# Dilated attention, mLSTM and gated feed-forward layers over 512 tokens

A Trainium2 kernel in Tile, and a series of changes to it. Each change is traced through the code, then its result is given.

The kernel carries a 512 by 1024 residual through an attention layer, a feed-forward layer, an mLSTM layer and a second feed-forward layer. Except in `gates`, each projection streams weight chunks through `wraw`, splits weights and activations into high and low `F32R` parts, and sums three products per 128-row block in PSUM banks of tags `acc`, `s`, `o` and `t` (3, 2, 2 and 1 slots). Every chunk of `project`, `project_tokens` and `ffn_in` ends in `advance()`, which counts a tick and traces the deferred functions that are due, sorted by tick and then by registration. In the mLSTM layer these are `sums`, `exponents`, `stack`, `weights`, `numerators` and `outputs`, so that head work is traced between projection chunks. Data dependences and slot releases are tracked for every tile, while `run` and `fenced` add order edges among TensorE instructions only.

## The inputs

The reference program's inputs, by name, type and shape:

~~~text
x: float32 [1, 512, 1024]
positions: int32 [1, 512]
attn_norm: float32 [1, 1024]
attn_w_in: float32 [1, 1024, 9216]
attn_w_out: float32 [1, 1024, 1024]
mlstm_norm: float32 [1, 1024]
mlstm_w_in: float32 [1, 1024, 3088]
mlstm_conv_w: float32 [1, 4, 1024]
mlstm_conv_b: float32 [1, 1024]
mlstm_ig_bias: float32 [1, 8]
mlstm_fg_bias: float32 [1, 8]
mlstm_head_gain: float32 [1, 1024]
mlstm_w_out: float32 [1, 1024, 1024]
ffn_norm: float32 [2, 1024]
ffn_w_in: float32 [2, 1024, 5632]
ffn_w_out: float32 [2, 2816, 1024]
final_norm: float32 [1024]
~~~

## The kernel

This version passes the check below. Parts that the changes do not touch are left out, as marked.

~~~python
import itertools
import math
from contextlib import ExitStack, nullcontext
import numpy as np
import concourse.bass as bass
import concourse.tile as tile
from concourse import mybir
from concourse._compat import with_exitstack
F32 = mybir.dt.float32
F32R = mybir.dt.float32r
I32 = mybir.dt.int32
AF = mybir.ActivationFunctionType
ALU = mybir.AluOpType
AX = mybir.AxisListType
P = 128
SEQ = 512
D = 1024
KC = D // P
TB = SEQ // P
HEADS = 8
D_FF = 2816
FC = D_FF // P
EPS = 1e-6
NEG = -1e30
QK_SCALE = 128.0 ** -0.5
TWO_PI = 2.0 * math.pi
ROUND = 1.5 * 2.0 ** 23
C1 = 6.28125
C2 = float(np.float32(np.uint32(np.float32(TWO_PI - C1).view(np.uint32) & 0xFFFFF000).view(np.float32)))
C3 = float(np.float32(TWO_PI - C1 - C2))
RUN_AT = (2, 3, 5, 10)
LAST_AT = (2, 4)
STACK_AT = (9, 11, 14, 16)
HEAD_AT = ((9, 11, 13), (10, 13, 15), (12, 15, 17), (13, 16, 18), (15, 18, 19), (16, 19, 21), (18, 21, 22), (19, 21, 23))
W_BUFS = 3
SPLITS = [(0, 0), (0, 1), (1, 0)]
K_ID, K_MB, K_INV, K_SGN, K_MT, K_MA, K_M1, K_M2, K_G, K_END = (
    0, 128, 132, 133, 134, 262, 518, 646, 774, 902)
def shape_constants():
# ... lines 40 to 52 left out
    c[:, K_INV] = np.tile(inv, 8)
# ... lines 54 to 60 left out
):
# ... lines 62 to 64 left out
    def pool(stack, name, **kw):
        return stack.enter_context(tc.tile_pool(name=name, bufs=1, **kw))
    cp = pool(ctx, "const")
    xp = pool(ctx, "act")
    wp = pool(ctx, "w")
    ps = pool(ctx, "psum", space=bass.MemoryType.PSUM)
    cst = cp.tile([P, K_MA], F32, name="cst")
    ident = cst[:, K_ID:K_ID + P]
    mask_causal_t = cst[:, K_MT:K_MT + P]
    nc.sync.dma_start(cst[:, :K_MT], consts[:, :K_MT])
    attn_rows = cp.tile([KC, P], F32, name="attn_rows")
    nc.gpsimd.dma_start(attn_rows, attn_norm.rearrange("a (r p) -> (a r) p", p=P))
    ones = cp.tile([P, 1], F32, name="ones")
    nc.vector.memset(ones, 1.0)
    ones_r = cp.tile([P, P], F32R, name="ones_r")
    nc.vector.tensor_copy(ones_r, ones.to_broadcast([P, P]))
    idle_w = xp.tile([P, SEQ], F32R, tag="xl%d" % (KC - 1), name="idle_w")
    nc.vector.tensor_copy(idle_w, ones.to_broadcast([P, SEQ]))
    idle_ps = ps.tile([P, 512], F32, tag="t", name="idle", bufs=1)
    def idle(n):
        for i in range(n):
            nc.tensor.matmul(idle_ps, ones_r, idle_w, start=True, stop=True)
    idle(10)
    cols = cp.tile([P, 80], F32, name="cols")
    rows = cp.tile([80 - KC, P], F32, name="rows")
    row_of = {"attn": 0}
    def load_rows():
        r0 = KC
        for key, src in (
            ("mlstm", mlstm_norm[0:1]), ("ffn", ffn_norm), ("head", mlstm_head_gain[0:1]),
            ("convb", mlstm_conv_b[0:1]), ("convw", mlstm_conv_w[0]),
        ):
            flat = src.rearrange("a (r p) -> (a r) p", p=P)
            n = flat.shape[0]
            row_of[key] = r0
            nc.gpsimd.dma_start(rows[r0 - KC:r0 - KC + n, :], flat)
            r0 += n
    def transpose_rows():
        tp = ps.tile([P, 512], F32, tag="t", name="rowsT", bufs=1)
        nc.tensor.transpose(tp[:, :80 - KC], rows, ident[:80 - KC, :80 - KC])
        nc.vector.tensor_copy(cols[:, KC:], tp[:, :80 - KC])
    def col(key, i):
        return cols[:, row_of[key] + i:row_of[key] + i + 1]
    later = []
    tick = [0]
    order = itertools.count()
    def defer(n, fn):
        later.append((tick[0] + n, next(order), fn))
    def advance():
        tick[0] += 1
        run_deferred(lambda t: t <= tick[0])
    def run_deferred(due=lambda t: True):
        while True:
            ready = sorted((e for e in later if due(e[0])), key=lambda e: e[:2])
            if not ready:
                return
            later.remove(ready[0])
            ready[0][2]()
    fence = [None]
    def last_on(engine):
        for ins in reversed(nc.cur_bb.bb.instructions):
            if ins.engine == engine:
                return ins
    def last_on_pe():
        return last_on(mybir.EngineType.PE)
    def run(*fns):
        n0 = len(nc.cur_bb.bb.instructions)
        with tc.issue_after(last_on_pe()):
            for fn in fns:
                fn()
        end = last_on_pe()
        for ins in nc.cur_bb.bb.instructions[n0:]:
            if ins.engine == end.engine and ins is not end:
                tc.add_manual_dep(end, ins.name, mybir.DependencyInfo(
                    mybir.DependencyClass.NoSync, mybir.DependencyReason.DATA), reason="run")
        fence[0] = end
    def fenced():
        return tc.issue_after(fence[0]) if fence[0] is not None else nullcontext()
    def acc_tile(name):
        return ps.tile([P, 512], F32, tag="acc", name=name, bufs=3)
    def rsqrt_newton(tp_pool, v, n, name, y=None):
        if y is None:
            y = tp_pool.tile([P, n], F32, tag="rs_y%d" % n, name=name + "_y", bufs=2)
        a = tp_pool.tile([P, n], F32, tag="rs_a%d" % n, name=name + "_a", bufs=2)
        nc.vector.tensor_single_scalar(a.bitcast(I32), v.bitcast(I32), 1, op=ALU.arith_shift_right)
        nc.vector.tensor_scalar(y.bitcast(I32), a.bitcast(I32), -1, 0x5F3759DF, op0=ALU.mult, op1=ALU.add)
        for _ in range(3):
            nc.vector.scalar_tensor_tensor(a, y, -0.5, y, op0=ALU.mult, op1=ALU.mult)
            nc.vector.tensor_tensor(a, a, v, op=ALU.mult)
            nc.vector.scalar_tensor_tensor(y, a, 1.5, y, op0=ALU.add, op1=ALU.mult)
        return y
    def load_chunk(src, shape, name):
        n = int(np.prod(shape[1:]))
        view = lambda t: t[:, :n].rearrange("p (a b) -> p a b", a=shape[1])
        raw = wp.tile([P, 1024], F32, tag="wraw", name=name + "_w", bufs=W_BUFS)
        nc.sync.dma_start(view(raw), src)
        return raw, n, view, name
    def split_chunk(chunk):
        raw, n, view, name = chunk
        hi = wp.tile([P, 1024], F32R, tag="whi", name=name + "_h", bufs=W_BUFS)
        lo = wp.tile([P, 1024], F32R, tag="wlo", name=name + "_l", bufs=W_BUFS)
        nc.scalar.activation(hi[:, :n], raw[:, :n], AF.Copy)
        nc.vector.tensor_tensor(lo[:, :n], raw[:, :n], hi[:, :n].bitcast(F32), op=ALU.subtract)
        return view(hi), view(lo)
    def split_weights(src, shape, name):
        return split_chunk(load_chunk(src, shape, name))
    def weight_chunk(w2d, ch, c0, n, name):
        src = w2d[ch * 4 * P:(ch * 4 + n) * P, c0:c0 + 256].rearrange("(k p) n -> p k n", p=P)
        return load_chunk(src, [P, n, 256], name)
    def split_act(hi, lo, src, gain):
        if gain is None:
            nc.scalar.activation(hi, src, AF.Copy)
            nc.vector.tensor_tensor(lo, src, hi.bitcast(F32), op=ALU.subtract)
        else:
            nc.scalar.activation(hi, src, AF.Copy, scale=gain)
            nc.vector.scalar_tensor_tensor(lo, src, gain, hi.bitcast(F32), op0=ALU.mult, op1=ALU.subtract)
    def x_tiles(name):
        hi = [xp.tile([P, SEQ], F32R, tag="xh%d" % k, name="%s_h%d" % (name, k)) for k in range(KC)]
        lo = [xp.tile([P, SEQ], F32R, tag="xl%d" % k, name="%s_l%d" % (name, k)) for k in range(KC)]
        return hi, lo
    def multiply(acc, whl, pairs, ch, m, nk, ks=None):
        for k in ks or range(min(4, nk - 4 * ch)):
            kk = 4 * ch + k
            for a, b in SPLITS:
                nc.tensor.matmul(
                    acc, whl[a][:, k, m * P:(m + 1) * P], pairs[b][kk],
                    start=(kk == 0 and (a, b) == SPLITS[0]),
                    stop=(kk == nk - 1 and (a, b) == SPLITS[-1]))
    def project(pairs, w2d, c0, nk, evac, name, hook=None, ready=()):
        acc = [acc_tile("%s_%d" % (name, m)) for m in range(2)]
        for ch in range((nk + 3) // 4):
            n = min(4, nk - 4 * ch)
            whl = ready.pop(0) if ready else split_chunk(weight_chunk(w2d, ch, c0, n, "%s_k%d" % (name, ch)))
            for m in range(2):
                with fenced():
                    multiply(acc[m], whl, pairs, ch, m, nk)
                if 4 * ch + n == nk and hook is None:
                    evac(m, acc[m])
            if 4 * ch + n == nk and hook is not None:
                hook()
                for m in range(2):
                    evac(m, acc[m])
            advance()
    def project_tokens(pairs, w2d, c0, evac, name, tok=lambda t, tb: t[:, tb * P:(tb + 1) * P]):
        acc = [acc_tile("%s_%d" % (name, m)) for m in range(2)]
        for ch in range(KC // 4):
            whl = split_chunk(weight_chunk(w2d, ch, c0, 4, "%s_k%d" % (name, ch)))
            for m in range(2):
                with fenced():
                    for i, k in itertools.product(range(2), range(4)):
                        kk = ch * 4 + k
                        for a, b in SPLITS:
                            nc.tensor.matmul(
                                acc[m][:, i * 256:(i + 1) * 256],
                                tok(pairs[a][kk], 2 * m + i), whl[b][:, k, :],
                                start=(kk == 0 and i == 0 and (a, b) == SPLITS[0]),
                                stop=(kk == KC - 1 and (a, b) == SPLITS[-1]),
                                skip_group_check=True)
                if ch == KC // 4 - 1:
                    evac(m, acc[m])
            advance()
    def transpose_into(dst_ps, i, src, n=P):
        nc.tensor.transpose(dst_ps[:, i * n:(i + 1) * n], src, ident)
    def inverse_rms(v, name, box=None, then=None):
        r = npl.tile([P, TB], F32, tag="rtok", name=name + "r", bufs=2)
        rbc = npl.tile([P, SEQ], F32, tag="rbc", name=name + "rbc")
        parts = {}
        def finish():
            nc.vector.tensor_scalar(v, v, 1.0 / D, EPS, op0=ALU.mult, op1=ALU.add)
            rsqrt_newton(npl, v, TB, name + "r", r)
            rhl = npl.tile([P, 2, TB], F32R, tag="rhl", name=name + "rhl", bufs=2)
            nc.vector.tensor_copy(rhl[:, 0], r)
            nc.vector.tensor_tensor(rhl[:, 1], r, rhl[:, 0].bitcast(F32), op=ALU.subtract)
            for part in range(2):
                dg = parts[part] = npl.tile([P, SEQ], F32R, tag=("ssum", "sq")[part], name=name + "dg",
                                               bufs=1 + part)
                for tb in range(TB):
                    nc.vector.tensor_scalar(dg[:, tb * P:(tb + 1) * P], ident,
                                            rhl[:, part, tb:tb + 1].bitcast(F32), None, op0=ALU.mult)
        def hook():
            bp = ps.tile([P, 512], F32, tag="t", name=name + "bc", bufs=1)
            for part in range(2):
                nc.tensor.matmul(bp, ones_r, parts[part], start=(part == 0), stop=(part == 1))
            nc.vector.tensor_copy(rbc, bp)
            if then is not None:
                then(bp)
# ... lines 251 to 258 left out
    h = [hp.tile([P, SEQ], F32, tag="h", name="h%d" % k, bufs=KC + 1) for k in range(KC)]
    with ExitStack() as actx:
        ap = pool(actx, "attn")
        dp = pool(actx, "scratch", space=bass.MemoryType.DRAM)
        R = 32
        mask_part = cst[:, K_MB:K_MB + 4]
        acst = ap.tile([P, K_END - K_MA], F32, name="acst")
        part = lambda at, w: acst[:, at - K_MA:at - K_MA + w]
        mask_band, mask_causal, mask_dil, perm = part(K_MA, 2 * P), part(K_M1, P), part(K_M2, P), part(K_G, P)
        cosn, sinn = (ap.tile([R, SEQ], F32, tag="pt", name=nm, bufs=2) for nm in ("cosn", "sinn"))
        sinr = ap.tile([R, SEQ], F32, name="sinr")
        posi = ap.tile([P, SEQ], I32, tag="rt", name="posi", bufs=2)
        nc.scalar.dma_start(posi.rearrange("(c r) s -> c r s", c=4)[:, 0], positions[0:1].to_broadcast([4, SEQ]))
        warm = cp.tile([P, 1], F32, name="warm")
        nc.scalar.activation(warm, ones[:, 0:1], AF.Sin)
        tmp = ap.tile([P, 2, SEQ], F32, tag="vf", name="angles")
        ang, n, sn, cs = (tmp[:, 0, i * P:(i + 1) * P] for i in range(4))
        def rope_turns():
            nc.vector.memset(n, 0.0)
            for c in range(4):
                s = slice(32 * c, 32 * c + 1)
                nc.vector.tensor_copy(n[s], posi[s].rearrange("p (j c) -> p c j", c=4)[:, c])
            nc.vector.stream_shuffle(ang, n, [0] * 32)
            nc.vector.tensor_scalar(ang, ang, cst[:, K_INV:K_INV + 1], None, op0=ALU.mult)
            nc.vector.tensor_scalar(n, ang, 1.0 / TWO_PI, ROUND, op0=ALU.mult, op1=ALU.add)
        def rope_angles():
            nc.vector.tensor_scalar(n, n, ROUND, None, op0=ALU.subtract)
            for c in (C1, C2, C3):
                nc.vector.scalar_tensor_tensor(ang, n, -c, ang, op0=ALU.mult, op1=ALU.add)
            nc.vector.tensor_scalar(ang, ang, math.pi, -math.pi, op0=ALU.min, op1=ALU.max)
# ... lines 289 to 298 left out
        def tok_tile(name):
            return ap.tile([P, 2, SEQ], F32, tag="qk", name=name, bufs=6)
        xtok = ap.tile([P, TB, D], F32, tag="heads", name="x_tok")
        raws = [wp.tile([P, 1024], F32, tag="wraw", name="first%d_w" % i, bufs=W_BUFS) for i in range(2)]
# ... lines 303 to 314 left out
        def behind(fn, *args, engine=mybir.EngineType.PE):
            with tc.issue_after(last_on(engine)):
                fn(*args)
        def x_in(k):
            tag, bufs = banks[k]
            tp = xps[k] = ps.tile([P, 512], F32, tag=tag, name="xT%d" % k, bufs=bufs)
            for tb in range(TB):
                transpose_into(tp, tb, xtok[:, tb, k * P:(k + 1) * P])
            split_act(pair[0][k], pair[1][k], tp, col("attn", k))
        def gains():
            tp = ps.tile([P, 512], F32, tag="acc", name="arT", bufs=3)
            nc.tensor.transpose(tp[:, :KC], attn_rows, ident[:KC, :KC])
            nc.vector.tensor_copy(cols[:, :KC], tp[:, :KC])
        def x_keep(k):
            if k < 4:
                nc.vector.tensor_copy(h[k], xps[k])
            else:
                nc.scalar.activation(h[k], xps[k], AF.Copy)
        his = [wp.tile([P, 1024], F32R, tag="whi", name="first%d_h" % i, bufs=W_BUFS) for i in range(2)]
        los = [wp.tile([P, 1024], F32R, tag="wlo", name="first%d_l" % i, bufs=W_BUFS) for i in range(2)]
        facc = [ps.tile([P, 512], F32, tag="o", name="a0g0q_%d" % m, bufs=2) for m in range(2)]
        def first_split(q):
            hi, lo = piece(his, q), piece(los, q)
            nc.scalar.activation(hi, piece(raws, q), AF.Copy)
            nc.vector.tensor_tensor(lo, piece(raws, q), hi.bitcast(F32), op=ALU.subtract)
# ... lines 340 to 350 left out
        ss2 = ap.tile([P, 2, TB], F32, name="x_ss")
        def squares(hf):
            for tb in range(TB):
                sq = ap.tile([P, 512], F32, tag="v", name="x_sq", bufs=3)
                nc.scalar.activation(sq, xtok[:, tb, hf * 512:(hf + 1) * 512], AF.Square,
                                     accum_out=ss2[:, hf, tb:tb + 1])
        ACT, DVE = mybir.EngineType.Activation, mybir.EngineType.DVE
        def both(fn, *args):
            with tc.issue_after(last_on(ACT)):
                behind(fn, *args, engine=DVE)
        def x_quarter(q):
            for k in (2 * q, 2 * q + 1):
                behind(x_in, k)
# ... lines 364 to 388 left out
        v = npl.tile([P, TB], F32, tag="rs_v4", name="xv", bufs=2)
# ... lines 390 to 397 left out
        rnat = ap.tile([P, TB], F32, name="rnat")
        def natural_rstd():
            ex = ap.tile([P, TB, 4], F32, name="rnat_ex")
            nc.vector.tensor_tensor(ex, rtok.unsqueeze(2).to_broadcast([P, TB, 4]),
                                    mask_part.unsqueeze(1).to_broadcast([P, TB, 4]), op=ALU.mult)
            tp = ps.tile([P, 512], F32, tag="t", name="rnat_ps", bufs=1)
            nc.tensor.matmul(tp[:, :16], perm, ex.rearrange("p b c -> p (b c)"), start=True, stop=True)
            ex2 = ap.tile([P, 4, TB], F32, name="rnat_ex2")
# ... lines 406 to 410 left out
        def by_block(t):
            return t.rearrange("p (c b j) -> p b c j", c=4, b=TB)
        def in_order(t):
            return t.rearrange("p (b c j) -> p b c j", c=4, b=TB)
        def rope_scale(bp):
            nc.vector.tensor_tensor(sinr, bp[:R], sinn, op=ALU.mult)
            nc.vector.tensor_tensor(rbc[:R], bp[:R], cosn, op=ALU.mult)
        shift = [(k + 16) % 32 for k in range(32)]
        def rope_part(sh, m, acc):
            nc.vector.stream_shuffle(sh[:, m, :], acc[:R], shift)
        def rotate(t, sh, blocks):
            nc.vector.tensor_tensor(sh, sh, sinr.unsqueeze(1).to_broadcast([R, 2, SEQ]), op=ALU.mult)
            if blocks:
                for i in range(2):
                    nc.vector.tensor_tensor(in_order(t[:R, i]), in_order(t[:R, i]), by_block(sh[:, i]), op=ALU.add)
            else:
                nc.vector.tensor_tensor(t[:R], t[:R], sh, op=ALU.add)
        o_all = []
        def o_head(k):
            if not o_all:
                o_all.append(ap.tile([P, HEADS, SEQ], F32, tag="heads", name="oT"))
            return o_all[0][:, k]
        def attention_pair(pr):
            nm = "a%d" % pr
            mx = ap.tile([P, 2, 2, 4], F32, tag="mx", name=nm + "mx", bufs=2)
            nb = ap.tile([P, 2, 2, 4], F32, tag="nb", name=nm + "nb", bufs=2)
            dn = ap.tile([P, 2, 2, 4], F32, tag="dn", name=nm + "dn", bufs=2)
            own = ap.tile([P, 2, 2, 2, 4], F32, tag="own", name=nm + "own", bufs=2)
            oth = ap.tile([P, 2, 2, 2, 4], F32, tag="oth", name=nm + "oth", bufs=2)
            p = [ap.tile([P, 15, P], F32, tag="p", name="%sp%d" % (nm, i), bufs=3) for i in range(2)]
            p0, p12 = [t[:, :7] for t in p], [t[:, 7:] for t in p]
            pts, vt, weight = {}, [], []
            def score_bank(i, name):
                return ps.tile([P, 512], F32, tag="so"[i], name=name, bufs=2)
# ... lines 445 to 494 left out
            def exchange():
                ex = ap.tile([P, 2, 2, 2, 4, 4], F32, tag="ex", name=nm + "ex")
# ... lines 497 to 501 left out
                xps = ps.tile([P, 512], F32, tag="t", name=nm + "xps", bufs=1)
                nc.tensor.matmul(xps[:, :P], perm, ex.rearrange("p s o i b c -> p (s o i b c)"), start=True, stop=True)
                ex2 = ap.tile([P, 8, 4, 4], F32, tag="ex2", name=nm + "ex2")
# ... lines 505 to 510 left out
            def joint():
                exchange()
                cf = ap.tile([P, 16], F32, tag="cf", name=nm + "cf", bufs=2)
                ee = ap.tile([P, 2, 16], F32, tag="ee", name=nm + "ee", bufs=2)
# ... lines 515 to 526 left out
            def weigh(i):
                cf4 = weight[0]
                for b in range(4):
                    pb = max(2 * b - 1, 0)
                    blk = p0[i][:, pb:2 * b + 1, :].rearrange("p a b -> p (a b)")
                    nc.vector.tensor_scalar(blk, blk, cf4[:, 0, i, b:b + 1], None, op0=ALU.mult)
                for c in range(4):
                    blk = p12[i].rearrange("p (g c) k -> p c g k", g=2)[:, c]
                    nc.vector.tensor_scalar(blk, blk, cf4[:, 1, i, c:c + 1], None, op0=ALU.mult)
            def turn():
                for i in range(2):
                    tp = ps.tile([P, 512], F32, tag="s", name=nm + "vT", bufs=2)
                    for b in range(TB):
                        transpose_into(tp, b, vf0[:, i, b * P:(b + 1) * P])
                    for b in range(TB):
                        nc.scalar.activation(v0[:, b, i * P:(i + 1) * P], tp[:, b * P:(b + 1) * P], AF.Copy,
                                             scale=rnat[:, b:b + 1])
            def transposes(i):
                t = ap.tile([P, 4, 15, R], F32, tag="p", name=nm + "pB", bufs=3)
                nc.vector.transpose(t.rearrange("p b n i -> p n b i"), p[i])
                d = pts[i] = dp.tile([4, R, 4, 15 * R], F32, tag="d", name=nm + "pD", bufs=2)
                for a in range(4):
                    nc.gpsimd.dma_start(d.rearrange("b j a x -> a j b x")[a],
                                        t[R * a:R * (a + 1)].rearrange("p b n i -> p b (n i)"))
            def bring(i):
                pt = ap.tile([P, 4, 15, R], F32, tag="pt", name=nm + "pT", bufs=2)
                nc.gpsimd.dma_start(pt.rearrange("p a n i -> p (a n i)"), pts[i].rearrange("b j a x -> (b j) (a x)"))
                pts[i] = pt
            def values(i, out=None):
                pt = pts[i]
                hs = slice(i * P, (i + 1) * P)
                op = ps.tile([P, 512], F32, tag="o", name=nm + "o", bufs=2)
# ... lines 559 to 574 left out
            for g in range(3):
# ... lines 576 to 578 left out
                for part in range(2):
                    t = tok_tile("%sg%d_%s" % (nm, g, "qk"[part]))
                    sh = ap.tile([R, 2, SEQ], F32, tag="rt", name="rot", bufs=2)
                    def evac(m, acc, t=t, sh=sh, g=g):
                        if g == 0:
                            nc.vector.tensor_tensor(in_order(t[:, m]), by_block(acc), by_block(rbc), op=ALU.mult)
                        else:
                            nc.vector.tensor_tensor(t[:, m], acc, rbc, op=ALU.mult)
                        rope_part(sh, m, acc)
                    start = pr == 0 and g == 0 and part == 0
                    if start:
                        def first_evac(evac=evac):
                            bc_hook()
                            for m in range(2):
                                evac(m, facc[m])
# ... lines 594 to 613 left out
            for g in range(3):
                v = ap.tile([P, TB, 256], F32, tag="v", name="%sv%d" % (nm, g), bufs=3)
                vt.append(v)
                def evac_v(m, acc, v=v):
                    for i in range(2):
                        tb = 2 * m + i
                        nc.scalar.activation(v[:, tb, :], acc[:, i * 256:(i + 1) * 256], AF.Copy,
                                             scale=rtok[:, tb:tb + 1])
                if g == 0:
                    vf0, v0 = ap.tile([P, 2, SEQ], F32, tag="vf", name=nm + "vf"), v
                    def evac_f(m, acc, vf=vf0):
                        nc.scalar.activation(in_order(vf[:, m]), by_block(acc), AF.Copy)
# ... lines 626 to 634 left out
        def add_to_h(c):
            def evac(m, acc):
                nc.vector.tensor_tensor(h[2 * c + m], acc, h[2 * c + m], op=ALU.add)
            return evac
        def out_project(pairs, w2d, nk, name, first=0, end=KC // 2):
            for c in range(first, end):
                project(pairs, w2d, c * 256, nk, add_to_h(c), "%s%d" % (name, c))
        assert not later
        acc = [[acc_tile("awo0_%d" % m) for m in range(2)],
               [ps.tile([P, 512], F32, tag="s", name="awo1_%d" % m, bufs=2) for m in range(2)]]
        def out_part(c, whl, ch, ks=None, last=False):
            for m in range(2):
                with fenced():
                    multiply(acc[c][m], whl, pair, ch, m, KC, ks)
                if last:
                    add_to_h(c)(m, acc[c][m])
        def out_weights(c, ch):
            return split_chunk(weight_chunk(attn_w_out[0], ch, c * 256, 4, "awo%d_k%d" % (c, ch)))
# ... lines 653 to 663 left out
    def norm(key, k0, name):
        pair = x_tiles(name)
        ssum = npl.tile([P, SEQ], F32, tag="ssum", name=name + "ssum")
        for k in range(KC):
# ... lines 668 to 670 left out
            else:
                sq = npl.tile([P, SEQ], F32, tag="sq", name=name + "sq", bufs=2)
                nc.scalar.activation(sq, h[k], AF.Square)
                nc.vector.tensor_tensor(ssum, ssum, sq, op=ALU.add)
        v = npl.tile([P, TB], F32, tag="rs_v4", name=name + "v", bufs=2)
        box = {}
        def sums():
            sp = ps.tile([P, 512], F32, tag="t", name=name + "ss", bufs=1)
            for tb in range(TB):
                nc.tensor.matmul(sp[:, tb:tb + 1], ssum[:, tb * P:(tb + 1) * P], ones[:, 0:1],
                                 start=True, stop=True)
            nc.vector.tensor_copy(v, sp[:, :TB])
            box["finish"]()
# ... lines 684 to 686 left out
    def ffn_in(layer, fp, pair, rbc, hook):
        wi = ffn_w_in[layer]
        ah = [fp.tile([P, SEQ], F32R, name="f%dah%d" % (layer, j)) for j in range(FC)]
        al = [fp.tile([P, SEQ], F32R, name="f%dal%d" % (layer, j)) for j in range(FC)]
        banks = itertools.cycle(("acc", "acc", "acc", "s", "s", "o", "o"))
        for j in range(0, FC, 2):
            nm = "f%dj%d" % (layer, j)
            acc = {}
            for half in range(2):
                for m in range(2):
                    tag = next(banks)
                    acc[half, m] = ps.tile([P, 512], F32, tag=tag, name="%s_%d%d" % (nm, half, m),
                                           bufs=3 if tag == "acc" else 2)
            gates = {}
            for ch in range(KC // 4):
                for half in range(2):
# ... lines 703 to 705 left out
                    if ch == KC // 4 - 1:
                        if j == 0 and half == 0:
                            hook()
                        for m in range(2):
                            t = fp.tile([P, SEQ], F32, tag="gu%d" % half, name=nm + "gu", bufs=3 - half)
# ... lines 711 to 714 left out
                            else:
                                nc.gpsimd.tensor_tensor(t, t, gates[m], op=ALU.mult)
                                split_act(ah[j + m], al[j + m], t, None)
                    advance()
        return ah, al
    pair, rbc, _, hook = norm("ffn", 0, "n1")
    with ExitStack() as fctx:
        fp = pool(fctx, "ffn0")
        a = ffn_in(0, fp, pair, rbc, hook)
        old, h = h, []
        def natural(c):
            def evac(m, acc):
                t = hp.tile([P, SEQ], F32, tag="h", name="hn%d" % (2 * c + m), bufs=KC + 1)
                nc.vector.tensor_tensor(t.rearrange("p (j c) -> p c j", c=4),
                                        acc.rearrange("p (c j) -> p c j", c=4),
                                        old[2 * c + m].rearrange("p (c j) -> p c j", c=4), op=ALU.add)
                h.append(t)
            return evac
        for c in range(KC // 2):
            project(a, ffn_w_out[0], c * 256, FC, natural(c), "fo%d" % c)
    pair, rbc, rtok, hook = norm("mlstm", 0, "n2")
    w_in2 = mlstm_w_in[0]
    with ExitStack() as mctx:
        mp = pool(mctx, "mlstm")
        H = HEADS
        blk = lambda t: t.rearrange("p (b s) -> p b s", b=TB)
        FB = 32 * (TB - 1) + H
        def y_tile(k, name):
            return mp.tile([P, SEQ], F32, tag="my%d" % k, name=name)
        qk = [mp.tile([P, SEQ], F32, name="mqk%d" % k) for k in range(KC)]
        pre = [mp.tile([P, SEQ + 3], F32, name="pre%d" % i) for i in range(2)]
        for t in pre:
            nc.gpsimd.memset(t[:, 0:3], 0.0)
        def project_qk(c, hook=None):
            def evac(m, acc):
                nc.vector.tensor_tensor(pre[m][:, 3:], acc, rbc, op=ALU.mult)
            project(pair, w_in2, c * 256, KC, evac, "mqk%d" % c, hook=hook)
        def convolve(c):
            for m in range(2):
                j = 2 * c + m
                u = mp.tile([P, SEQ], F32, tag="conv", name="conv%d" % j, bufs=2)
                nc.vector.tensor_scalar(u, pre[m][:, 0:SEQ], col("convw", j), None, op0=ALU.mult)
                for w in range(1, 4):
                    nc.vector.scalar_tensor_tensor(u, pre[m][:, w:w + SEQ], col("convw", w * KC + j), u,
                                                   op0=ALU.mult, op1=ALU.add)
                nc.scalar.activation(qk[j], u, AF.Silu, bias=col("convb", j))
        vaug = mp.tile([P, TB, H, P + 1], F32, name="vaug")
        for tb in range(TB):
            nc.gpsimd.memset(vaug[:, tb, :, P:P + 1], 1.0)
        def project_v(pr):
            def evac(m, acc):
                for i in range(2):
                    tb = 2 * m + i
                    nc.scalar.activation(
                        vaug[:, tb, 2 * pr:2 * pr + 2, 0:P],
                        acc[:, i * 256:(i + 1) * 256].rearrange("p (h d) -> p h d", h=2),
                        AF.Copy, scale=rtok[:, tb:tb + 1])
            project_tokens(pair, w_in2, D + pr * 256, evac, "mv%d" % pr)
        graw = mp.tile([P, KC, 2 * H], F32, name="graw")
        nc.scalar.dma_start(graw, w_in2[:, 3 * D:3 * D + 2 * H].rearrange("(k p) n -> p k n", p=P))
        bias2 = mp.tile([H, 2], F32, name="gbias")
        nc.scalar.dma_start(bias2[:, 0:1], mlstm_ig_bias.rearrange("o h -> h o"))
        nc.scalar.dma_start(bias2[:, 1:2], mlstm_fg_bias.rearrange("o h -> h o"))
        sel = mp.tile([P, H, P], F32R, name="sel")
# ... lines 779 to 783 left out
        def gates():
            gh = wp.tile([P, KC, P], F32R, tag="whi", name="gates_h", bufs=W_BUFS)
            nc.gpsimd.memset(gh.bitcast(F32), 0.0)
            for o in range(2):
                s = slice(32 * o, 32 * o + H)
                w = graw[:, :, o * H:(o + 1) * H]
                nc.scalar.activation(gh[:, :, s], w, AF.Copy)
                nc.vector.tensor_tensor(gh[:, :, 64 + 32 * o:64 + 32 * o + H], w, gh[:, :, s].bitcast(F32),
                                        op=ALU.subtract)
            for k in range(KC):
                for b_ in range(2):
                    nc.tensor.matmul(gacc, gh[:, k, :], pair[b_][k], start=(k == 0 and b_ == 0),
                                     stop=(k == KC - 1 and b_ == 1))
        fblk = mp.tile([FB, P], F32, name="fblk")
        eblk = mp.tile([FB, P], F32, name="eblk")
        zblk = mp.tile([FB, P], F32, name="zblk")
        z2blk = mp.tile([FB, P], F32, name="z2blk")
# ... lines 801 to 805 left out
        mneg = mp.tile([P, SEQ], F32R, name="mneg")
        nc.gpsimd.memset(mneg.bitcast(F32), 0.0)
        base = tick[0]
        project_v(0)
        gates()
        hook()
        ve = nc.vector
# ... lines 813 to 841 left out
        ve.tensor_tensor(emn, mt, bl, op=ALU.add)
        nc.scalar.activation(emn, emn, AF.Exp, scale=-1.0)
        npair = TB * (TB + 1) // 2
        brow = [mp.tile([P, TB - kb, P], F32, tag="e%d" % kb, name="brow%d" % kb, bufs=2)[:H] for kb in range(TB)]
        bcol = mp.tile([P, npair + TB, H], F32, name="bcol")
        pidx = {}
        i = 0
        for kb in range(TB):
            for qb in range(kb, TB):
                pidx[kb, qb] = i
                to = brow[kb][:, qb - kb]
                if qb == kb:
                    ve.tensor_copy(to, ig[:, kb * P:(kb + 1) * P])
                else:
                    ve.tensor_scalar(to, brow[kb][:, qb - kb - 1], bl[:, qb * P - 1:qb * P], None, op0=ALU.add)
                i += 1
        def exponents():
            tp = ps.tile([P, 512], F32, tag="t", name="bT", bufs=1)
            for (kb, qb), i in pidx.items():
                nc.tensor.transpose(tp[:, i * H:(i + 1) * H], brow[kb][:, qb - kb], ident[:H, :H])
            for b in range(TB):
                i = npair + b
                nc.tensor.transpose(tp[:, i * H:(i + 1) * H], emn[:, b * P:(b + 1) * P], ident[:H, :H])
            nc.vector.tensor_copy(bcol.rearrange("p a b -> p (a b)"), tp[:, :(npair + TB) * H])
        project_v(1)
        stacks = {}
        def stack(p):
            for i in range(2):
                own, oth = slice(i * 64, i * 64 + 64), slice(64 - i * 64, 128 - i * 64)
                q, k = qk[p][own], qk[4 + p][own]
                ks = mp.tile([P, SEQ], F32R, tag="ks%d" % i, name="ks%d_%d" % (p, i), bufs=2)
                qs = mp.tile([P, SEQ], F32R, tag="qs%d" % i, name="qs%d_%d" % (p, i), bufs=2)
                nc.scalar.activation(ks[own], k, AF.Copy)
                nc.vector.tensor_tensor(ks[oth], k, ks[own].bitcast(F32), op=ALU.subtract)
                nc.scalar.activation(qs[own], q, AF.Copy)
                nc.scalar.activation(qs[oth], q, AF.Copy)
                ql = mp.tile([P, SEQ], F32R, tag="ql%d" % i, name="ql%d_%d" % (p, i), bufs=2)
                nc.vector.tensor_tensor(ql[own], q, qs[own].bitcast(F32), op=ALU.subtract)
                nc.gpsimd.tensor_copy(ql[oth], ql[own].bitcast(F32))
                stacks[2 * p + i] = (ks, qs, ql)
        y = [None] * H
        sms, nums, yts = {}, {}, {}
        def weights(hh):
            nm = "m%d" % hh
            ks, qs, ql = stacks[hh]
            nb = ps.tile([P, 512], F32, tag="t", name=nm + "nb", bufs=1)
            nc.tensor.matmul(nb, sel[:, hh, :], mneg, start=True, stop=True)
            tmp = mp.tile([P, TB, P], F32, tag="dtmp", name=nm + "d", bufs=2)
            nc.vector.tensor_tensor(tmp, blk(nb), mask_causal_t.unsqueeze(1).to_broadcast([P, TB, P]), op=ALU.add)
            sm = []
            for kb in range(TB):
                w = SEQ - kb * P
                e = mp.tile([P, w], F32, tag="e%d" % kb, name=nm + "e", bufs=2)
                bias = lambda qb: bcol[:, pidx[kb, qb], hh:hh + 1]
                nc.scalar.activation(e[:, :P], tmp[:, kb, :], AF.Exp, bias=bias(kb))
                for qb in range(kb + 1, TB):
                    o = (qb - kb) * P
                    nc.scalar.activation(e[:, o:o + P], nb[:, qb * P:(qb + 1) * P], AF.Exp, bias=bias(qb))
                sp = ps.tile([P, 512], F32, tag="s", name=nm + "s", bufs=2)
                nc.tensor.matmul(sp[:, :w], ks[:, kb * P:(kb + 1) * P], qs[:, kb * P:], start=True, stop=False)
                nc.tensor.matmul(sp[:, :w], ks[:, kb * P:(kb + 1) * P], ql[:, kb * P:], start=False, stop=True)
                nc.vector.scalar_tensor_tensor(e, sp[:, :w], 0.125, e, op0=ALU.mult, op1=ALU.mult)
                sm.append(e)
            sms[hh] = sm
        def numerators(hh):
            nm = "m%d" % hh
            sm = sms[hh]
            num = [ps.tile([P, 512], F32, tag="o", name=nm + "num", bufs=2) for _ in range(2)]
            nv = lambda qb: num[qb // 2][:, (qb % 2) * 256:(qb % 2) * 256 + P + 1]
            for qb in range(TB):
                for kb in range(qb + 1):
                    o = (qb - kb) * P
                    nc.tensor.matmul(nv(qb), sm[kb][:, o:o + P], vaug[:, kb, hh, :],
                                     start=(kb == 0), stop=(kb == qb))
            rr = mp.tile([P, TB], F32, tag="rr", name=nm + "rr", bufs=2)
            aa = mp.tile([P, TB], F32, tag="aa", name=nm + "aa", bufs=2)
            s2 = mp.tile([P, TB], F32, tag="s2", name=nm + "s2", bufs=2)
            for t in range(2):
                den = num[t].rearrange("p (a b) -> p a b", a=2)[:, :, P]
                nc.vector.tensor_copy(rr[:, 2 * t:2 * t + 2], den)
            nc.vector.scalar_tensor_tensor(aa, rr, -1.0, rr, op0=ALU.mult, op1=ALU.max)
            nc.vector.tensor_tensor(aa, aa, bcol[:, npair:, hh], op=ALU.max)
            nc.vector.reciprocal(rr, aa)
            for qb in range(TB):
                junk = mp.tile([P, P], F32, tag="junk", name=nm + "j", bufs=2)
                nc.scalar.activation(junk, nv(qb)[:, :P], AF.Square, scale=rr[:, qb:qb + 1],
                                     accum_out=s2[:, qb:qb + 1])
            nc.vector.tensor_scalar(s2, s2, 1.0 / P, EPS, op0=ALU.mult, op1=ALU.add)
            rq = rsqrt_newton(mp, s2, TB, nm + "rq")
            nc.vector.tensor_tensor(rr, rr, rq, op=ALU.mult)
            yt = mp.tile([P, SEQ], F32, tag="yt", name=nm + "yt", bufs=2)
            for qb in range(TB):
                nc.vector.tensor_scalar(yt[:, qb * P:(qb + 1) * P], nv(qb)[:, :P], rr[:, qb:qb + 1], None,
                                        op0=ALU.mult)
            yts[hh] = yt
        def outputs(hh):
            tp = ps.tile([P, 512], F32, tag="t", name="m%dyT" % hh, bufs=1)
            for qb in range(TB):
                transpose_into(tp, qb, yts[hh][:, qb * P:(qb + 1) * P])
            y[hh] = y_tile(hh, "y%d" % hh)
            nc.scalar.activation(y[hh], tp, AF.Copy)
        def at_tick(t, fn):
            defer(base + t - tick[0], fn)
        at_tick(8, exponents)
        for p, t in enumerate(STACK_AT):
            at_tick(t, lambda p=p: stack(p))
        for hh, (t0_, t1_, t2_) in enumerate(HEAD_AT):
            at_tick(t0_, lambda hh=hh: weights(hh))
            at_tick(t1_, lambda hh=hh: numerators(hh))
            at_tick(t2_, lambda hh=hh: outputs(hh))
        for c in (0, 2, 1, 3):
            project_qk(c)
            convolve(c)
        project_v(2)
        project_v(3)
        ypair = x_tiles("yo")
        hg = mp.tile([P, H], F32, name="halfgain")
        nc.vector.tensor_scalar(hg, cols[:, row_of["head"]:row_of["head"] + H], 0.5, None, op0=ALU.mult)
        for c in range(KC // 2):
            def evac(m, acc, c=c):
                j = 2 * c + m
                t = mp.tile([P, SEQ], F32, tag="conv", name="og%d" % j, bufs=2)
                nc.vector.tensor_tensor(t, acc, rbc, op=ALU.mult)
                nc.scalar.activation(t, t, AF.Tanh, scale=0.5)
                nc.vector.scalar_tensor_tensor(y[j], t, 1.0, y[j], op0=ALU.add, op1=ALU.mult)
            project(pair, w_in2, 2 * D + c * 256, KC, evac, "mo%d" % c)
        run_deferred()
        for j in range(H):
            split_act(ypair[0][j], ypair[1][j], y[j], hg[:, j:j + 1])
    out_project(ypair, mlstm_w_out[0], KC, "mwo")
    pair, rbc, _, hook = norm("ffn", KC, "n3")
    with ExitStack() as fctx:
        fp = pool(fctx, "ffn1")
        gbc = fp.tile([P, D], F32, name="gbc")
        nc.gpsimd.dma_start(gbc, final_norm.unsqueeze(0).to_broadcast([P, D]))
        a = ffn_in(1, fp, pair, rbc, hook)
        ht = [[None, None] for _ in range(TB)]
        def residual(i):
            tb, n = i // 2, i % 2
            tp = ps.tile([P, 512], F32, tag="so"[i % 2], name="hT%d" % i, bufs=2)
            for k in range(4):
                transpose_into(tp, k, h[4 * n + k][:, tb * P:(tb + 1) * P])
            t = xp.tile([P, SEQ], F32, tag="xh%d" % i, name="ht%d" % i)
            nc.scalar.activation(t, tp, AF.Copy)
            ht[tb][n] = t
        wo = ffn_w_out[1]
        NCH = FC // 2
        fss = fp.tile([P, TB, 3], F32, name="fss")
        fpre, fv, fr, fa = (fp.tile([P, TB], F32, name="f" + n) for n in ("pre", "v", "r", "a"))
# ... lines 991 to 993 left out
        for n in range(2):
            acc = ([acc_tile("fin%d" % i) for i in range(3)] + [ps.tile([P, 512], F32, tag="t", name="fin3", bufs=1)]
                   if n == 0 else
                   [ps.tile([P, 512], F32, tag=tg, name="fin4", bufs=2) for tg in ("s", "s", "o", "o")]
                   + [acc_tile("fin5")])
            tiles = [(tb, tb, slice(0, 512)) for tb in range(TB)]
            if n == 1:
                tiles[-1:] = [(TB - 1, TB - 1, slice(0, 256)), (TB, TB - 1, slice(256, 512))]
            def mm(whl, ch, i, tb, cs):
                for k in range(2):
                    kk = 2 * ch + k
                    for a_, b_ in SPLITS:
                        nc.tensor.matmul(acc[i][:, cs], a[a_][kk][:, tb * P:(tb + 1) * P], whl[b_][:, k, cs],
                                         start=(kk == 0 and (a_, b_) == SPLITS[0]),
                                         stop=(kk == FC - 1 and (a_, b_) == SPLITS[-1]))
            def load(ch):
                src = wo[ch * 2 * P:(ch + 1) * 2 * P, n * 512:(n + 1) * 512].rearrange("(k p) n -> p k n", p=P)
                return split_weights(src, [P, 2, 512], "fw%d_%d" % (n, ch))
# ... lines 1012 to 1019 left out
            for at, tb, cs in tiles:
# ... lines 1021 to 1024 left out
                junk = npl.tile([P, SEQ], F32, tag="sq", name="fsq", bufs=2)
# ... lines 1026 to 1047 left out
_INS = ['x', 'positions', 'attn_norm', 'attn_w_in', 'attn_w_out', 'mlstm_norm', 'mlstm_w_in',
        'mlstm_conv_w', 'mlstm_conv_b', 'mlstm_ig_bias', 'mlstm_fg_bias', 'mlstm_head_gain',
        'mlstm_w_out', 'ffn_norm', 'ffn_w_in', 'ffn_w_out', 'final_norm']
def kernel(**inputs):
# ... lines 1052 to 1057 left out
    for name, a in feed:
        arrays[f"in_{name}_dram"] = a
        args.append(nc.dram_tensor(f"in_{name}_dram", a.shape, mybir.dt.from_np(a.dtype), kind="ExternalInput").ap())
    args.append(nc.dram_tensor("out_0_dram", (1, SEQ, D), F32, kind="ExternalOutput").ap())
# ... lines 1062 to 1066 left out
~~~

## The check

Each version is built for the chip and then run in the instruction-level simulator with its race detector on. The run must end, and the outputs must be finite and agree with the reference within bounds. A version can fail by a data race (a PSUM bank conflict among them), a semaphore race, a deadlock, NaN or inf, wrong values, a read of memory that it has not written, or a refusal by the build. The simulator fills memory that was never written with NaN and refuses most reads of bytes that still belong to an earlier tile. Tile gives a tile its slot at its first write; tiles of one tag take their slots in the order in which the code first writes them, while other ready work may be reordered; a deadlock over slots is found when the kernel is built.

## Change 1, to the kernel above

~~~diff
--- before.py
+++ after.py
@@ -31,7 +31,7 @@
 RUN_AT = (2, 3, 5, 10)
 LAST_AT = (2, 4)
 STACK_AT = (9, 11, 14, 16)
-HEAD_AT = ((9, 11, 13), (10, 13, 15), (12, 15, 17), (13, 16, 18), (15, 18, 19), (16, 19, 21), (18, 21, 22), (19, 21, 23))
+WEIGHTS_AT = (10, 11, 12, 13, 15, 16, 18, 19)
 W_BUFS = 3
 SPLITS = [(0, 0), (0, 1), (1, 0)]
 K_ID, K_MB, K_INV, K_SGN, K_MT, K_MA, K_M1, K_M2, K_G, K_END = (
@@ -222,6 +222,25 @@
                                 skip_group_check=True)
                 if ch == KC // 4 - 1:
                     evac(m, acc[m])
+            advance()
+    def project_tokens_wide(pairs, parts, accs, evac, name, chunks=range(KC // 2)):
+        w = 512 // len(parts)
+        for ch in chunks:
+            raw = wp.tile([P, 1024], F32, tag="wraw", name="%s_k%d_w" % (name, ch), bufs=W_BUFS)
+            for i, part in enumerate(parts):
+                nc.sync.dma_start(raw.rearrange("p (k g n) -> p k g n", k=2, n=w)[:, :, i],
+                                  part[2 * ch * P:2 * (ch + 1) * P].rearrange("(k p) n -> p k n", p=P))
+            whl = split_chunk((raw, 1024, lambda t: t.rearrange("p (k n) -> p k n", k=2), "%s_k%d" % (name, ch)))
+            for tb in range(TB):
+                with fenced():
+                    for k in range(2):
+                        kk = 2 * ch + k
+                        for a, b in SPLITS:
+                            nc.tensor.matmul(accs[tb], pairs[a][kk][:, tb * P:(tb + 1) * P], whl[b][:, k, :],
+                                             start=(kk == 0 and (a, b) == SPLITS[0]),
+                                             stop=(kk == KC - 1 and (a, b) == SPLITS[-1]))
+                if ch == KC // 2 - 1:
+                    evac(tb, accs[tb])
             advance()
     def transpose_into(dst_ps, i, src, n=P):
         nc.tensor.transpose(dst_ps[:, i * n:(i + 1) * n], src, ident)
@@ -806,7 +825,13 @@
         mneg = mp.tile([P, SEQ], F32R, name="mneg")
         nc.gpsimd.memset(mneg.bitcast(F32), 0.0)
         base = tick[0]
-        project_v(0)
+        wide = [ps.tile([P, 512], F32, tag=tag, name="mv0", bufs=2) for tag in "soso"]
+        def evac_wide(tb, acc):
+            nc.scalar.activation(vaug[:, tb, 0:4, 0:P], acc.rearrange("p (h d) -> p h d", h=4), AF.Copy,
+                                 scale=rtok[:, tb:tb + 1])
+        def first_values(chunks):
+            project_tokens_wide(pair, [w_in2[:, D:D + 512]], wide, evac_wide, "mv0", chunks)
+        first_values((0, 1))
         gates()
         hook()
         ve = nc.vector
@@ -863,7 +888,7 @@
                 i = npair + b
                 nc.tensor.transpose(tp[:, i * H:(i + 1) * H], emn[:, b * P:(b + 1) * P], ident[:H, :H])
             nc.vector.tensor_copy(bcol.rearrange("p a b -> p (a b)"), tp[:, :(npair + TB) * H])
-        project_v(1)
+        first_values((2, 3))
         stacks = {}
         def stack(p):
             for i in range(2):
@@ -906,7 +931,7 @@
         def numerators(hh):
             nm = "m%d" % hh
             sm = sms[hh]
-            num = [ps.tile([P, 512], F32, tag="o", name=nm + "num", bufs=2) for _ in range(2)]
+            num = [ps.tile([P, 512], F32, tag="os"[hh == H - 1], name=nm + "num", bufs=2) for _ in range(2)]
             nv = lambda qb: num[qb // 2][:, (qb % 2) * 256:(qb % 2) * 256 + P + 1]
             for qb in range(TB):
                 for kb in range(qb + 1):
@@ -935,7 +960,7 @@
                                         op0=ALU.mult)
             yts[hh] = yt
         def outputs(hh):
-            tp = ps.tile([P, 512], F32, tag="t", name="m%dyT" % hh, bufs=1)
+            tp = ps.tile([P, 512], F32, tag="to"[hh == H - 1], name="m%dyT" % hh, bufs=1 + (hh == H - 1))
             for qb in range(TB):
                 transpose_into(tp, qb, yts[hh][:, qb * P:(qb + 1) * P])
             y[hh] = y_tile(hh, "y%d" % hh)
@@ -945,10 +970,13 @@
         at_tick(8, exponents)
         for p, t in enumerate(STACK_AT):
             at_tick(t, lambda p=p: stack(p))
-        for hh, (t0_, t1_, t2_) in enumerate(HEAD_AT):
-            at_tick(t0_, lambda hh=hh: weights(hh))
-            at_tick(t1_, lambda hh=hh: numerators(hh))
-            at_tick(t2_, lambda hh=hh: outputs(hh))
+        for hh, t in enumerate(WEIGHTS_AT):
+            at_tick(t, lambda hh=hh: weights(hh))
+        num, out_ = (lambda hh: lambda: numerators(hh)), (lambda hh: lambda: outputs(hh))
+        for t, fns in ((12, [num(0)]), (13, [num(1)]), (15, [out_(0), num(2)]), (16, [out_(1), num(3)]),
+                       (18, [out_(2), num(4)]), (19, [out_(3), num(5)]), (20, [num(6)]),
+                       (21, [out_(4), num(7), out_(5)]), (23, [out_(6), out_(7)])):
+            at_tick(t, lambda fns=fns: run(*fns))
         for c in (0, 2, 1, 3):
             project_qk(c)
             convolve(c)
~~~

The change computes the first four value heads in `project_tokens_wide` over `s` and `o` banks, and defers `numerators` and `outputs` through `run`, with `weights` at `WEIGHTS_AT`. Two things are to be checked: whether the four `wide` accumulators are released before other tiles need those banks, and whether each `weights` call can get its `e` slots without waiting on matmuls ordered behind its own.

The four `wide` tiles have the tags `"soso"`, so they fill both `s` and both `o` slots. In `first_values((2, 3))`, at `ch == KC // 2 - 1`, `evac_wide` reads each of them before the count reaches `base` + 4. `weights(0)` takes `s` at tick 10 and `numerators(0)` takes `o` at tick 12. The accumulators are released in time.

The `weights` loop is registered before the `run` groups, so tick 12 traces `weights(2)` and then `num(0)`. Tags `e0` to `e3` have two slots each, held by heads 0 and 1. Head 0's are last read by the matmuls of `num(0)`. `run` puts those behind `last_on_pe()`, which is the `ql` matmul of `weights(2)` for `kb` 3.

That matmul needs an `s` slot. The `sp` tiles of `kb` 0 and 1 hold both until the vector multiply of `sp` into `e` reads them. That multiply needs head 2's `e`, whose `Exp` waits for head 0's slot, which waits for `num(0)`. The circle is closed, and none of its members can issue.

Verdict: it deadlocks.

Result: the version deadlocked.

~~~text
DeadlockException: Deadlock detected!
Tile m3nb_7560 (needed by I-7561, InstMatmult from kernel.py::913) is waiting for a slot of tag 't' of pool 'psum' (bufs=1); all of that tag's slots are held by m2nb_7410.
Tile m2s_7434 (needed by I-7435, InstMatmult from kernel.py::926) is waiting for a slot of tag 's' of pool 'psum' (bufs=2); all of that tag's slots are held by m2s_7419, m2s_7427.
Tile m2e_7414 (needed by I-7415, InstActivation from kernel.py::921) is waiting for a slot of tag 'e0' of pool 'mlstm' (bufs=2); all of that tag's slots are held by m0e_7252, m1e_7348.
Tile m2e_7423 (needed by I-7424, InstActivation from kernel.py::921) is waiting for a slot of tag 'e1' of pool 'mlstm' (bufs=2); all of that tag's slots are held by m0e_7261, m1e_7357.
[cut]
~~~

## Change 2, to the kernel above

~~~diff
--- before.py
+++ after.py
@@ -31,7 +31,7 @@
 RUN_AT = (2, 3, 5, 10)
 LAST_AT = (2, 4)
 STACK_AT = (9, 11, 14, 16)
-HEAD_AT = ((9, 11, 13), (10, 13, 15), (12, 15, 17), (13, 16, 18), (15, 18, 19), (16, 19, 21), (18, 21, 22), (19, 21, 23))
+WEIGHTS_AT = (10, 11, 12, 13, 15, 16, 18, 19)
 W_BUFS = 3
 SPLITS = [(0, 0), (0, 1), (1, 0)]
 K_ID, K_MB, K_INV, K_SGN, K_MT, K_MA, K_M1, K_M2, K_G, K_END = (
@@ -222,6 +222,25 @@
                                 skip_group_check=True)
                 if ch == KC // 4 - 1:
                     evac(m, acc[m])
+            advance()
+    def project_tokens_wide(pairs, parts, accs, evac, name, chunks=range(KC // 2)):
+        w = 512 // len(parts)
+        for ch in chunks:
+            raw = wp.tile([P, 1024], F32, tag="wraw", name="%s_k%d_w" % (name, ch), bufs=W_BUFS)
+            for i, part in enumerate(parts):
+                nc.sync.dma_start(raw.rearrange("p (k g n) -> p k g n", k=2, n=w)[:, :, i],
+                                  part[2 * ch * P:2 * (ch + 1) * P].rearrange("(k p) n -> p k n", p=P))
+            whl = split_chunk((raw, 1024, lambda t: t.rearrange("p (k n) -> p k n", k=2), "%s_k%d" % (name, ch)))
+            for tb in range(TB):
+                with fenced():
+                    for k in range(2):
+                        kk = 2 * ch + k
+                        for a, b in SPLITS:
+                            nc.tensor.matmul(accs[tb], pairs[a][kk][:, tb * P:(tb + 1) * P], whl[b][:, k, :],
+                                             start=(kk == 0 and (a, b) == SPLITS[0]),
+                                             stop=(kk == KC - 1 and (a, b) == SPLITS[-1]))
+                if ch == KC // 2 - 1:
+                    evac(tb, accs[tb])
             advance()
     def transpose_into(dst_ps, i, src, n=P):
         nc.tensor.transpose(dst_ps[:, i * n:(i + 1) * n], src, ident)
@@ -753,7 +772,7 @@
             for m in range(2):
                 j = 2 * c + m
                 u = mp.tile([P, SEQ], F32, tag="conv", name="conv%d" % j, bufs=2)
-                nc.vector.tensor_scalar(u, pre[m][:, 0:SEQ], col("convw", j), None, op0=ALU.mult)
+                nc.scalar.activation(u, pre[m][:, 0:SEQ], AF.Copy, scale=col("convw", j))
                 for w in range(1, 4):
                     nc.vector.scalar_tensor_tensor(u, pre[m][:, w:w + SEQ], col("convw", w * KC + j), u,
                                                    op0=ALU.mult, op1=ALU.add)
@@ -806,7 +825,13 @@
         mneg = mp.tile([P, SEQ], F32R, name="mneg")
         nc.gpsimd.memset(mneg.bitcast(F32), 0.0)
         base = tick[0]
-        project_v(0)
+        wide = [ps.tile([P, 512], F32, tag=tag, name="mv0", bufs=2) for tag in "soso"]
+        def evac_wide(tb, acc):
+            nc.scalar.activation(vaug[:, tb, 0:4, 0:P], acc.rearrange("p (h d) -> p h d", h=4), AF.Copy,
+                                 scale=rtok[:, tb:tb + 1])
+        def first_values(chunks):
+            project_tokens_wide(pair, [w_in2[:, D:D + 512]], wide, evac_wide, "mv0", chunks)
+        first_values((0, 1))
         gates()
         hook()
         ve = nc.vector
@@ -863,7 +888,7 @@
                 i = npair + b
                 nc.tensor.transpose(tp[:, i * H:(i + 1) * H], emn[:, b * P:(b + 1) * P], ident[:H, :H])
             nc.vector.tensor_copy(bcol.rearrange("p a b -> p (a b)"), tp[:, :(npair + TB) * H])
-        project_v(1)
+        first_values((2, 3))
         stacks = {}
         def stack(p):
             for i in range(2):
@@ -906,7 +931,7 @@
         def numerators(hh):
             nm = "m%d" % hh
             sm = sms[hh]
-            num = [ps.tile([P, 512], F32, tag="o", name=nm + "num", bufs=2) for _ in range(2)]
+            num = [ps.tile([P, 512], F32, tag="os"[hh == H - 1], name=nm + "num", bufs=2) for _ in range(2)]
             nv = lambda qb: num[qb // 2][:, (qb % 2) * 256:(qb % 2) * 256 + P + 1]
             for qb in range(TB):
                 for kb in range(qb + 1):
@@ -929,13 +954,13 @@
             nc.vector.tensor_scalar(s2, s2, 1.0 / P, EPS, op0=ALU.mult, op1=ALU.add)
             rq = rsqrt_newton(mp, s2, TB, nm + "rq")
             nc.vector.tensor_tensor(rr, rr, rq, op=ALU.mult)
-            yt = mp.tile([P, SEQ], F32, tag="yt", name=nm + "yt", bufs=2)
+            yt = mp.tile([P, SEQ], F32, tag="yt", name=nm + "yt", bufs=3)
             for qb in range(TB):
                 nc.vector.tensor_scalar(yt[:, qb * P:(qb + 1) * P], nv(qb)[:, :P], rr[:, qb:qb + 1], None,
                                         op0=ALU.mult)
             yts[hh] = yt
         def outputs(hh):
-            tp = ps.tile([P, 512], F32, tag="t", name="m%dyT" % hh, bufs=1)
+            tp = ps.tile([P, 512], F32, tag="to"[hh == H - 1], name="m%dyT" % hh, bufs=1 + (hh == H - 1))
             for qb in range(TB):
                 transpose_into(tp, qb, yts[hh][:, qb * P:(qb + 1) * P])
             y[hh] = y_tile(hh, "y%d" % hh)
@@ -945,10 +970,13 @@
         at_tick(8, exponents)
         for p, t in enumerate(STACK_AT):
             at_tick(t, lambda p=p: stack(p))
-        for hh, (t0_, t1_, t2_) in enumerate(HEAD_AT):
-            at_tick(t0_, lambda hh=hh: weights(hh))
-            at_tick(t1_, lambda hh=hh: numerators(hh))
-            at_tick(t2_, lambda hh=hh: outputs(hh))
+        num, out_ = (lambda hh: lambda: numerators(hh)), (lambda hh: lambda: outputs(hh))
+        for t, fns in ((12, [num(0)]), (13, [num(1)]), (15, [out_(0), num(2)]), (16, [out_(1), num(3)]),
+                       (18, [out_(2), num(4)]), (19, [out_(3), num(5)]), (20, [num(6)]),
+                       (21, [out_(4), num(7), out_(5)]), (23, [out_(6), out_(7)])):
+            at_tick(t, lambda fns=fns: run(*fns))
+        for hh, t in enumerate(WEIGHTS_AT):
+            at_tick(t, lambda hh=hh: weights(hh))
         for c in (0, 2, 1, 3):
             project_qk(c)
             convolve(c)
~~~

The change adds `project_tokens_wide`, registers the `run` groups before the `weights` calls, gives `yt` three slots, and moves the first convolution product to the Scalar engine. Two things are to be checked: whether at each shared tick the `numerators` that free `e` slots precede the `weights` that take them, and whether `activation` with a `col` scale writes the same `u` before the later taps.

`run_deferred` sorts by tick and then by registration, and the `run` groups are registered ahead of the `weights` loop. At ticks 12, 13, 15, 16, 18 and 19 the groups trace `num(0)` to `num(5)`, followed by `weights(2)` to `weights(7)`, one for one. Each `e` tag has two slots, so each such call takes the slot that the `num` just traced has read for the last time. Heads 0 and 1 take the free slot and the one `brow` leaves after `exponents` at tick 8. Of the three `yt` slots, head 6 at tick 20 gets head 3's, read at tick 19. Each `s`, `o` and `t` tile has its last read traced before a later tile needs its slot, the `wide` ones before `base` + 4. The edges of `run` and `fenced` point to earlier instructions, so the traced order can complete.

The activation writes all 512 columns of `u`. The Trainium skill, "ScalarE: Activation LUTs", states that a per-partition scale is applied in one fp32 multiply-add before the function, so `AF.Copy` yields the product `tensor_scalar` gave. The first later tap reads `u`, and that tracked dependence makes it wait for the activation.

Verdict: it passes the check.

Result: the version passed the check.

## Change 3, on top of change 2

This one passes the check and is taken as given; later changes start from it.

~~~diff
--- before.py
+++ after.py
@@ -772,7 +772,7 @@
             for m in range(2):
                 j = 2 * c + m
                 u = mp.tile([P, SEQ], F32, tag="conv", name="conv%d" % j, bufs=2)
-                nc.scalar.activation(u, pre[m][:, 0:SEQ], AF.Copy, scale=col("convw", j))
+                nc.vector.tensor_scalar(u, pre[m][:, 0:SEQ], col("convw", j), None, op0=ALU.mult)
                 for w in range(1, 4):
                     nc.vector.scalar_tensor_tensor(u, pre[m][:, w:w + SEQ], col("convw", w * KC + j), u,
                                                    op0=ALU.mult, op1=ALU.add)
~~~

## Change 4, on top of change 3

~~~diff
--- before.py
+++ after.py
@@ -954,7 +954,7 @@
             nc.vector.tensor_scalar(s2, s2, 1.0 / P, EPS, op0=ALU.mult, op1=ALU.add)
             rq = rsqrt_newton(mp, s2, TB, nm + "rq")
             nc.vector.tensor_tensor(rr, rr, rq, op=ALU.mult)
-            yt = mp.tile([P, SEQ], F32, tag="yt", name=nm + "yt", bufs=3)
+            yt = mp.tile([P, SEQ], F32, tag="yt", name=nm + "yt", bufs=2)
             for qb in range(TB):
                 nc.vector.tensor_scalar(yt[:, qb * P:(qb + 1) * P], nv(qb)[:, :P], rr[:, qb:qb + 1], None,
                                         op0=ALU.mult)
~~~

The change reduces the slots of tag `yt` from three to two. Two things are to be checked: whether the `yt` write in `numerators(6)` can wait for the transposes of `outputs(4)`, traced a tick later, without those waiting on it, and whether the `o`, `s` and `t` banks held meanwhile are not needed by anything that `outputs(4)` must follow.

Heads 2 to 5 write `yt` after `out_(0)` to `out_(3)`, traced first in the same groups, so at tick 20 heads 4 and 5 hold both `yt` slots. The TensorE part of `num(6)` is its matmuls, which read `sm` and `vaug` and write two `o` banks. The `yt` write is a Vector instruction after them. The fence is the last of those matmuls. `mo2`'s first chunk is fenced behind it, and at tick 21 `out_(4)` goes behind that chunk. Nothing on this path reads head 6's `yt`, so its write waits one way. Head 7's write likewise waits for `out_(5)`, whose transposes follow `num(7)`'s matmuls and need no head 7 `yt`.

Head 6 holds both `o` banks until its write, and `out_(7)` asks for one at tick 23. `mo2` accumulates in `acc`. `out_(4)` needs `t`, left by head 7's `nb` after its `Exp` reads. Those fill head 7's `e`, in slots that `num(5)` released earlier at tick 19, and the multiplies into `e` free `s`. `out_(4)` needs no bank that head 6 holds, so the wait ends.

Verdict: it passes the check.

Result: the version passed the check.
